# Layer 0 start-up: raw-input first projections scaled after the matmul, quadrant-packed norm statistics, earlier gpre load and Sqrt warm-up

A Trainium2 kernel in Tile, reviewed for correctness before it was run.

## The reference

~~~python
import math
import jax, jax.numpy as jnp
from jax import lax
import numpy as np
D_MODEL = 1024
BATCH = 1
SEQ = 1024
DEPTH = 2
DEC_BATCH = 8
DEC_SEQ = 4
PAST_LEN = 1024
PAGE_SIZE = 128
H_A = 4
DK_A = 32
DV_A = 64
RET_CHUNK = 128
RET_THETA = 10000.0
H_B = 8
KV_B = 2
G_B = H_B // KV_B
HD_B = 64
WINDOW = 128
ROPE_THETA = 500000.0
ROT_B = HD_B // 4
W_C = 256
POOL_WINDOWS = (2, 4, 8, 16)
N_POOL = 4
GC = W_C // N_POOL
POOL_HIST = 15
H_D = 4
DK_D = 64
DV_D = 64
HGRN_CHUNK = 16
W_A = H_A * DV_A
W_B = H_B * HD_B
W_D = H_D * DV_D
N_BRANCH = 4
BRANCH_WIDTHS = (W_A, W_B, W_C, W_D)
W_MIX = W_A + W_B + W_C + W_D
IN_WIDTHS = (
    H_A * DK_A, H_A * DK_A, W_A, W_A,
    H_B * HD_B, KV_B * HD_B, KV_B * HD_B, W_B,
    W_C, W_C,
    H_D * DK_D, H_D * DK_D, W_D, W_D,
    N_BRANCH * D_MODEL,
)
D_IN = sum(IN_WIDTHS)
EPS = 1e-6
kernel_name = "hybrid_gated_parallel_decoder_step"
def rms_norm(x, g=None):
    xf = x.astype(jnp.float32)
    y = xf * lax.rsqrt(jnp.mean(xf * xf, axis=-1, keepdims=True) + EPS)
    if g is not None:
        y = y * g.astype(jnp.float32)
    return y.astype(x.dtype)
def rope(x, pos, rot_dim, theta):
    half = rot_dim // 2
    inv = jnp.power(theta, -jnp.arange(half, dtype=jnp.float32) / half)
    ang = pos.astype(jnp.float32)[:, None] * inv[None, :]
    cos = jnp.cos(ang)[None, :, None, :]
    sin = jnp.sin(ang)[None, :, None, :]
    xf = x.astype(jnp.float32)
    x1 = xf[..., :half]
    x2 = xf[..., half:rot_dim]
    out = jnp.concatenate([x1 * cos - x2 * sin, x2 * cos + x1 * sin, xf[..., rot_dim:]], axis=-1)
    return out.astype(x.dtype)
def retention(q, k, v, s0):
    B, T, H, DK = q.shape
    DV = v.shape[-1]
    C = math.gcd(T, RET_CHUNK)
    n = T // C
    f32 = jnp.float32
    q = q.astype(f32).reshape(B, n, C, H, DK)
    k = k.astype(f32).reshape(B, n, C, H, DK)
    v = v.astype(f32).reshape(B, n, C, H, DV)
    lg = jnp.log1p(-jnp.power(2.0, -5.0 - jnp.arange(H, dtype=f32)))
    idx = jnp.arange(C, dtype=f32)
    rel = idx[:, None] - idx[None, :]
    dmask = jnp.where(rel[None] >= 0, jnp.exp(jnp.maximum(rel, 0.0)[None] * lg[:, None, None]), 0.0)
    scores = jnp.einsum('bnthd,bnshd->bnhts', q, k) * dmask[None, None]
    o = jnp.einsum('bnhts,bnshe->bnthe', scores, v)
    q_dec = q * jnp.exp((idx[:, None] + 1.0) * lg[None, :])[:, :, None]
    k_dec = k * jnp.exp((C - 1.0 - idx)[:, None] * lg[None, :])[:, :, None]
    kv = jnp.einsum('bnshd,bnshe->nbhde', k_dec, v)
    cdec = jnp.exp(C * lg)[None, :, None, None]
    def step(s, kv_n):
        return cdec * s + kv_n, s
    s_fin, s_starts = lax.scan(step, s0.astype(f32), kv)
    o = o + jnp.einsum('bnthd,nbhde->bnthe', q_dec, s_starts)
    return o.reshape(B, T, H, DV), s_fin
def hgrn2_scan(q, k, v, log_f, s0):
    B, T, H, DK = q.shape
    DV = v.shape[-1]
    C = math.gcd(T, HGRN_CHUNK)
    n = T // C
    f32 = jnp.float32
    q = q.astype(f32).reshape(B, n, C, H, DK)
    k = k.astype(f32).reshape(B, n, C, H, DK)
    v = v.astype(f32).reshape(B, n, C, H, DV)
    b = jnp.cumsum(log_f.astype(f32).reshape(B, n, C, H, DK), axis=2)
    causal = jnp.tril(jnp.ones((C, C), dtype=bool))
    diff = b[:, :, :, None] - b[:, :, None, :]
    w = jnp.exp(jnp.where(causal[None, None, :, :, None, None], diff, -jnp.inf))
    scores = jnp.einsum('bnthd,bntshd,bnshd->bnhts', q, w, k)
    o = jnp.einsum('bnhts,bnshe->bnthe', scores, v)
    b_last = b[:, :, -1]
    q_dec = q * jnp.exp(b)
    k_dec = k * jnp.exp(b_last[:, :, None] - b)
    kv = jnp.einsum('bnshd,bnshe->nbhde', k_dec, v)
    cdec = jnp.moveaxis(jnp.exp(b_last), 1, 0)[..., None]
    def step(s, xs):
        dec, kv_n = xs
        return dec * s + kv_n, s
    s_fin, s_starts = lax.scan(step, s0.astype(f32), (cdec, kv))
    o = o + jnp.einsum('bnthd,nbhde->bnthe', q_dec, s_starts)
    return o.reshape(B, T, H, DV), s_fin
def swa_sink_attention(q, k, v, k_buf, v_buf, sink, start):
    B, T = q.shape[:2]
    Bq = WINDOW if T % WINDOW == 0 else T
    nb = T // Bq
    L = WINDOW + Bq
    k_ext = jnp.concatenate([k_buf.astype(k.dtype), k], axis=1)
    v_ext = jnp.concatenate([v_buf.astype(v.dtype), v], axis=1)
    ctx = jnp.arange(nb)[:, None] * Bq + jnp.arange(L)[None, :]
    kb = k_ext[:, ctx].astype(jnp.float32)
    vb = v_ext[:, ctx].astype(jnp.float32)
    qb = q.astype(jnp.float32).reshape(B, nb, Bq, KV_B, G_B, HD_B)
    q_pos = start + jnp.arange(T).reshape(nb, Bq)
    k_pos = start - WINDOW + ctx
    dist = q_pos[:, :, None] - k_pos[:, None, :]
    mask = (dist >= 0) & (dist <= WINDOW) & (k_pos[:, None, :] >= 0)
    s = jnp.einsum('bnqkgd,bnlkd->bnkgql', qb, kb) * (HD_B ** -0.5)
    s = jnp.where(mask[None, :, None, None], s, -jnp.inf)
    sink_col = jnp.broadcast_to(sink.astype(jnp.float32).reshape(KV_B, G_B)[None, None, :, :, None, None],
                                s.shape[:-1] + (1,))
    p = jax.nn.softmax(jnp.concatenate([s, sink_col], axis=-1), axis=-1)[..., :-1]
    o = jnp.einsum('bnkgql,bnlkd->bnqkgd', p, vb)
    return o.reshape(B, T, H_B * HD_B), k_ext[:, -WINDOW:], v_ext[:, -WINDOW:]
def pool_mix(u, hist, w_pool, pool_scale, start):
    B, T, _ = u.shape
    ext_raw = jnp.concatenate([hist.astype(u.dtype), u], axis=1)
    ext = ext_raw.astype(jnp.float32)
    cs = jnp.concatenate([jnp.zeros((B, 1, W_C), jnp.float32), jnp.cumsum(ext, axis=1)], axis=1)
    end = cs[:, POOL_HIST + 1:]
    pos = start + jnp.arange(T)
    outs = []
    for g, w in enumerate(POOL_WINDOWS):
        sl = slice(g * GC, (g + 1) * GC)
        win = end[..., sl] - cs[:, POOL_HIST + 1 - w: POOL_HIST + 1 - w + T, sl]
        cnt = jnp.minimum(pos + 1, w).astype(jnp.float32)[None, :, None]
        outs.append(win / cnt)
    pooled = jnp.concatenate(outs, axis=-1) - u.astype(jnp.float32)
    mixed = jnp.einsum('btgc,gcd->btgd', pooled.reshape(B, T, N_POOL, GC),
                       w_pool.astype(jnp.float32)).reshape(B, T, W_C)
    return mixed * pool_scale.astype(jnp.float32), ext_raw[:, -POOL_HIST:]
def mixer_layer(x, start, s_ret, k_buf, v_buf, p_hist, s_hgrn, lb,
                w_in, w_branch, w_out, g_pre, g_post, sink, w_pool, pool_scale, g_hgrn):
    B, T, _ = x.shape
    dt = x.dtype
    h = rms_norm(x, g_pre)
    proj = h @ w_in
    split_idx = [int(i) for i in np.cumsum(IN_WIDTHS)[:-1]]
    (q_a, k_a, v_a, z_a, q_b, k_b, v_b, z_b, u_c, z_c,
     q_d, f_d, i_d, z_d, gl) = jnp.split(proj, split_idx, axis=-1)
    pos = start + jnp.arange(T)
    qa = rope(q_a.reshape(B, T, H_A, DK_A), pos, DK_A, RET_THETA)
    ka = rope(k_a.reshape(B, T, H_A, DK_A), pos, DK_A, RET_THETA) * (DK_A ** -0.5)
    o_a, s_ret_new = retention(qa, ka, v_a.reshape(B, T, H_A, DV_A), s_ret)
    y_a = (rms_norm(o_a).reshape(B, T, W_A) * jax.nn.silu(z_a.astype(jnp.float32))).astype(dt)
    qb = rope(q_b.reshape(B, T, H_B, HD_B), pos, ROT_B, ROPE_THETA)
    kb = rope(k_b.reshape(B, T, KV_B, HD_B), pos, ROT_B, ROPE_THETA)
    o_b, k_new, v_new = swa_sink_attention(qb, kb, v_b.reshape(B, T, KV_B, HD_B), k_buf, v_buf, sink, start)
    y_b = (o_b * jax.nn.silu(z_b.astype(jnp.float32))).astype(dt)
    o_c, p_new = pool_mix(u_c, p_hist, w_pool, pool_scale, start)
    y_c = (o_c * jax.nn.silu(z_c.astype(jnp.float32))).astype(dt)
    f = lb + (1.0 - lb) * jax.nn.sigmoid(f_d.astype(jnp.float32))
    o_d, s_hgrn_new = hgrn2_scan(jax.nn.silu(q_d.astype(jnp.float32)).reshape(B, T, H_D, DK_D),
                                 (1.0 - f).reshape(B, T, H_D, DK_D),
                                 i_d.reshape(B, T, H_D, DV_D),
                                 jnp.log(f).reshape(B, T, H_D, DK_D), s_hgrn)
    y_d = (rms_norm(o_d, g_hgrn.reshape(H_D, DV_D)).reshape(B, T, W_D)
           * jax.nn.silu(z_d.astype(jnp.float32))).astype(dt)
    gates = jax.nn.sigmoid(gl.reshape(B, T, N_BRANCH, D_MODEL))
    ys = (y_a, y_b, y_c, y_d)
    off = 0
    merged = None
    for i in range(N_BRANCH):
        wd = BRANCH_WIDTHS[i]
        term = gates[:, :, i] * (ys[i] @ w_branch[off:off + wd])
        merged = term if merged is None else merged + term
        off += wd
    out = merged @ w_out
    x_new = x + rms_norm(out, g_post)
    return (x_new, s_ret_new.astype(dt), k_new.astype(dt), v_new.astype(dt),
            p_new.astype(dt), s_hgrn_new.astype(dt))
def trunk(x, start, s_ret, k_buf, v_buf, p_hist, s_hgrn, lb,
          w_in, w_branch, w_out, g_pre, g_post, attn_sink, w_pool, pool_scale, g_hgrn):
    acc = ([], [], [], [], [])
    for l in range(DEPTH):
        x, *st = mixer_layer(x, start, s_ret[l], k_buf[l], v_buf[l], p_hist[l], s_hgrn[l], lb[l],
                             w_in[l], w_branch[l], w_out[l], g_pre[l], g_post[l], attn_sink[l],
                             w_pool[l], pool_scale[l], g_hgrn[l])
        for a, s in zip(acc, st):
            a.append(s)
    return (x, jnp.stack(acc[0]), jnp.stack(acc[1]), jnp.stack(acc[2]),
            jnp.stack(acc[3]), jnp.stack(acc[4]))
def setup_inputs(seed: int = 0) -> dict:
    key = jax.random.key(seed)
    ks = jax.random.split(key, 17)
    def nrm(k, shape, s):
        return jax.random.normal(k, shape, jnp.float32) * s
    return {
        "x_prompt": nrm(ks[0], (BATCH, SEQ, D_MODEL), 1.0),
        "x_sample": nrm(ks[1], (DEC_BATCH, DEC_SEQ, D_MODEL), 1.0),
        "state_ret": nrm(ks[2], (DEPTH, DEC_BATCH, H_A, DK_A, DV_A), 0.5),
        "cache_swa_k": nrm(ks[3], (DEPTH, DEC_BATCH, WINDOW, KV_B, HD_B), 1.0),
        "cache_swa_v": nrm(ks[4], (DEPTH, DEC_BATCH, WINDOW, KV_B, HD_B), 1.0),
        "state_pool": nrm(ks[5], (DEPTH, DEC_BATCH, POOL_HIST, W_C), 1.0),
        "state_hgrn": nrm(ks[6], (DEPTH, DEC_BATCH, H_D, DK_D, DV_D), 0.5),
        "w_in": nrm(ks[7], (DEPTH, D_MODEL, D_IN), D_MODEL ** -0.5),
        "w_branch": nrm(ks[8], (DEPTH, W_MIX, D_MODEL), (W_MIX // N_BRANCH) ** -0.5),
        "w_out": nrm(ks[9], (DEPTH, D_MODEL, D_MODEL), D_MODEL ** -0.5),
        "g_pre": 1.0 + nrm(ks[10], (DEPTH, D_MODEL), 0.1),
        "g_post": 1.0 + nrm(ks[11], (DEPTH, D_MODEL), 0.1),
        "attn_sink": nrm(ks[12], (DEPTH, H_B), 0.5),
        "w_pool": nrm(ks[13], (DEPTH, N_POOL, GC, GC), GC ** -0.5),
        "pool_scale": 1.0 + nrm(ks[14], (DEPTH, W_C), 0.1),
        "g_hgrn": 1.0 + nrm(ks[15], (DEPTH, W_D), 0.1),
        "lower_bounds": nrm(ks[16], (DEPTH, H_D * DK_D), 0.1),
    }
def reference(x_prompt, x_sample, state_ret, cache_swa_k, cache_swa_v, state_pool, state_hgrn,
              w_in, w_branch, w_out, g_pre, g_post, attn_sink, w_pool, pool_scale, g_hgrn,
              lower_bounds):
    lb = jnp.cumsum(jax.nn.softmax(lower_bounds.astype(jnp.float32), axis=0), axis=0)
    lb = lb - lb[0]
    dt = x_prompt.dtype
    y_p, r_p, k_p, v_p, pool_p, h_p = trunk(
        x_prompt, 0,
        jnp.zeros((DEPTH, BATCH, H_A, DK_A, DV_A), dt),
        jnp.zeros((DEPTH, BATCH, WINDOW, KV_B, HD_B), dt),
        jnp.zeros((DEPTH, BATCH, WINDOW, KV_B, HD_B), dt),
        jnp.zeros((DEPTH, BATCH, POOL_HIST, W_C), dt),
        jnp.zeros((DEPTH, BATCH, H_D, DK_D, DV_D), dt),
        lb, w_in, w_branch, w_out, g_pre, g_post, attn_sink, w_pool, pool_scale, g_hgrn)
    y_s, r_s, k_s, v_s, pool_s, h_s = trunk(
        x_sample, PAST_LEN, state_ret, cache_swa_k, cache_swa_v, state_pool, state_hgrn,
        lb, w_in, w_branch, w_out, g_pre, g_post, attn_sink, w_pool, pool_scale, g_hgrn)
    return (y_p, y_s, r_p, k_p, v_p, pool_p, h_p, r_s, k_s, v_s, pool_s, h_s)
_drawn_inputs = setup_inputs
def setup_inputs(seed=0):
    import zlib
    import numpy as np
    out = dict(_drawn_inputs(seed))
    spreads = {}
    factors = {'attn_sink': 8.0}
    for name, (base, spread) in spreads.items():
        noise = np.random.default_rng([zlib.crc32(name.encode()), seed]).standard_normal(out[name].shape)
        drawn = base * np.exp(spread * noise) if base else spread * noise
        out[name] = __import__('jax').numpy.asarray(drawn.astype(out[name].dtype))
    for name, factor in factors.items():
        out[name] = (out[name] * factor).astype(out[name].dtype)
    return out
~~~

## The kernel before

This version passed the check below.

Parts that the change does not touch are left out, as marked.

~~~python
import math
from contextlib import ExitStack
import numpy as np
import concourse.bass as bass
import concourse.tile as tile
from concourse import mybir
F32 = mybir.dt.float32
F32R = mybir.dt.float32r
U8 = mybir.dt.uint8
AF = mybir.ActivationFunctionType
ALU = mybir.AluOpType
AX = mybir.AxisListType
DEPTH = 2
DM = 1024
SEQ = 1024
NB = 8
NS = 4
T = SEQ + NB * NS
KT = DM // 128
CH = [(0, 400), (400, 400), (800, 256)]
EPS = 1e-6
NEG = -1e30
RD, RA, RB = 1.0, 0.8, 0.85
T_QD, T_FD, T_ID, T_UC, T_ZC, T_QA, T_KA, T_VA, T_ZD, T_QB, T_KB, T_VB, T_ZA, T_ZB, T_G = (
    0, 2, 4, 6, 8, 10, 11, 12, 14, 16, 20, 21, 22, 24, 28)
CV = (4, 4, 4, 4, 0, 0, 0, 0)
NX, XM = 2, (1, 4)
BR_NK = {"A": 2, "B": 4, "C": 2, "D": 2}
BR_OFF = {"A": 0, "B": 2, "C": 6, "D": 8}
BR_IDX = {"A": 0, "B": 1, "C": 2, "D": 3}
# ... lines 31 to 34 left out
def _build(ctx, tc, nc, I, O):
    cp = ctx.enter_context(tc.tile_pool(name="cp", bufs=1))
    vp = ctx.enter_context(tc.tile_pool(name="vp", bufs=17))
    np_ = ctx.enter_context(tc.tile_pool(name="np", bufs=5))
    wp = ctx.enter_context(tc.tile_pool(name="wp", bufs=10))
    hp = ctx.enter_context(tc.tile_pool(name="hp", bufs=12))
    wt = ctx.enter_context(tc.tile_pool(name="wt", bufs=2))
    sm = ctx.enter_context(tc.tile_pool(name="sm", bufs=14))
    pp = ctx.enter_context(tc.tile_pool(name="pp", bufs=3, space=bass.MemoryType.PSUM))
    pm = ctx.enter_context(tc.tile_pool(name="pm", bufs=5, space=bass.MemoryType.PSUM))
    dr = ctx.enter_context(tc.tile_pool(name="dr", bufs=1, space=bass.MemoryType.DRAM))
    def V(dt=F32, name="v"):
        return vp.tile([128, 2, T], dt, tag="v", name=name)
    def N(n=400, dt=F32, name="n"):
        return np_.tile([128, n], dt, tag="n", name=name)
    def W(shape=(128, 512), dt=F32, name="w"):
        return wp.tile(list(shape), dt, tag="w", name=name)
    def H(shape=(128, 256), dt=F32, name="h"):
        return hp.tile(list(shape), dt, tag="h", name=name)
    def S(n, name="s"):
        return sm.tile([128, n], F32, tag="s", name=name)
    def PP(shape, name="ps"):
        return pp.tile(list(shape), F32, tag="p", name=name)
    def PM(shape, name="pq"):
        return pm.tile(list(shape), F32, tag="m", name=name)
    mm = nc.tensor.matmul
    vec = nc.vector
    act = nc.scalar
    gp = nc.gpsimd
    dma = nc.sync.dma_start
    ident = cp.tile([128, 128], F32, name="ident")
    blk1 = cp.tile([128, 128], F32R, name="blk1")
    blk1f = blk1.bitcast(F32)
    one = cp.tile([128, 128], F32, name="one")
    eps = cp.tile([128, 1], F32, name="eps")
    lvm = cp.tile([128, 4, 64], U8, name="lvm")
    vec.memset(eps, EPS)
    vec.memset(one, 1.0)
    xv = [V(F32, "xv") for _ in range(4)]
    def load_x(c):
        c0, n = CH[c]
        for k in range(4):
            dma(xv[k][:, :, c0:c0 + n], I["x"][:, 2 * k:2 * k + 2, c0:c0 + n])
    load_x(2)
    def load_consts():
        dma(ident, I["ident"])
        lvf = W((128, 256), F32, "lvf")
        dma(lvf, I["lvm"].rearrange("p a b -> p (a b)"))
        vec.tensor_copy(lvm.rearrange("p a b -> p (a b)"), lvf)
        b0 = W((128, 128), F32, "b0")
        dma(b0, I["blk"])
        vec.tensor_copy(blk1, b0)
        dma(lbt, I["lower"])
        for p in range(2):
            mx = S(1, "lbm")
            vec.tensor_reduce(mx, lbt[:, p, :], axis=AX.X, op=ALU.max, negate=True)
            ex = S(DEPTH, "lbe")
            act.activation(ex, lbt[:, p, :], AF.Exp, bias=mx)
            su = S(1, "lbs")
            vec.tensor_reduce(su, ex, axis=AX.X, op=ALU.add)
            vec.reciprocal(su, su)
            vec.tensor_scalar(ex, ex, su, None, op0=ALU.mult)
            for l in range(1, DEPTH):
                vec.tensor_add(ex[:, l:l + 1], ex[:, l:l + 1], ex[:, l - 1:l])
            for l in range(DEPTH):
                vec.tensor_sub(lb[:, l, p:p + 1], ex[:, l:l + 1], ex[:, 0:1])
        vec.tensor_scalar(omlb, lb, -1.0, 1.0, op0=ALU.mult, op1=ALU.add)
        for t_, n_ in ((gpost, "gpost"), (psc, "psc"), (ghg, "ghg"), (sink, "sink"), (sinks, "sinks")):
            dma(t_, I[n_])
        dma(bm, I["bm"])
        yield
    lbt = cp.tile([128, 2, DEPTH], F32, name="lbt")
    lb = cp.tile([128, DEPTH, 2], F32, name="lb")
    omlb = cp.tile([128, DEPTH, 2], F32, name="omlb")
    gpre = cp.tile([128, DEPTH, KT], F32, name="gpre")
    gpost = cp.tile([128, DEPTH, KT], F32, name="gpost")
    psc = cp.tile([128, DEPTH, 2], F32, name="psc")
    ghg = cp.tile([128, DEPTH, 2], F32, name="ghg")
    sink = cp.tile([128, DEPTH, 8], F32, name="sink")
    sinks = cp.tile([128, DEPTH, 2], F32, name="sinks")
    dma(gpre, I["gpre"])
    bm = cp.tile([32, 8], F32, name="bm")
    xmid = dr.tile([128, KT, T], F32, name="xmid")
    oA = dr.tile([128, DEPTH, 2, T], F32, name="oA")
    wend = []
    weights = {}
    wseq, wpos, wnext = [], {}, [0]
    def plan_w(key, src, n):
        wpos[key] = len(wseq)
        wseq.append((key, src, n))
    def load_w(key, src, n):
        if n <= 512:
            raw, hi, lo = W((128, n), F32, "br"), W((128, n), F32R, "bh"), W((128, n), F32R, "bl")
        else:
            raw = wt.tile([128, n], F32, tag="r", name="wr", bufs=1)
            hi = wt.tile([128, n], F32R, tag="h", name="wh", bufs=2)
            lo = wt.tile([128, n], F32R, tag="l", name="wl", bufs=2)
        dma(raw, src)
        act.copy(hi, raw)
        vec.tensor_sub(lo, raw, hi.bitcast(F32))
        weights[key] = (hi.rearrange("p (k m) -> p k m", m=128), lo.rearrange("p (k m) -> p k m", m=128))
    def prefetch(n):
        while wnext[0] < min(n, wend[-1]):
            load_w(*wseq[wnext[0]])
            wnext[0] += 1
    def get_w(key):
        if key in wpos:
            prefetch(wpos[key] + 1)
        return weights.pop(key)
    def load_halves(hi, lo, src):
        for h in range(2):
            sl = slice(512 * h, 512 * h + 512)
            raw = W((128, 512), F32, "wor")
            dma(raw, src[:, sl])
            act.copy(hi[:, sl], raw)
            vec.tensor_sub(lo[:, sl], raw, hi[:, sl].bitcast(F32))
    def load_v(key, src):
        v = V(F32R, "wv").rearrange("p a b -> p (a b)")
        hi, lo = v[:, 0:1024], v[:, 1024:2048]
        load_halves(hi, lo, src)
        weights[key] = [x.rearrange("p (k m) -> p k m", m=128) for x in (hi, lo)]
    def mm3(ps, w, n, hi, lo, nk):
        whi, wlo = w
        for k in range(nk):
            mm(ps, whi[:, k, :], hi(k), start=(k == 0), stop=False)
            mm(ps, whi[:, k, :], lo(k), start=False, stop=False)
            mm(ps, wlo[:, k, :], hi(k), start=False, stop=(k == nk - 1))
    def split(dhi, dlo, src):
        act.copy(dhi, src)
        vec.tensor_sub(dlo, src, dhi.bitcast(F32))
    def rms_rstd(ssum, n):
        ps = PM((128, n), "msps")
        mm(ps, one, ssum, start=True, stop=True)
        act.activation(ssum, ps, AF.Sqrt, bias=eps, scale=1.0 / DM)
        vec.reciprocal(ssum, ssum)
    def norm_stats(n, xk, rs):
        ps = PM((128, n), "msps")
        for k in range(KT):
            sq = W((128, n), F32, "sq")
            act.activation(sq, xk(k), AF.Square)
            mm(ps, one, sq, start=(k == 0), stop=(k == KT - 1))
        yield
        act.activation(rs, ps, AF.Sqrt, bias=eps, scale=1.0 / DM)
        vec.reciprocal(rs, rs)
    def norm_apply(l, c, xk, rs, hT):
        c0, n = CH[c]
        for k in range(KT):
            xs = xk(k)
            (gp if k % 2 else vec).tensor_mul(xs, xs, rs)
            hi = hT[0][k // 2][:, k % 2, c0:c0 + n]
            lo = hT[1][k // 2][:, k % 2, c0:c0 + n]
            g = gpre[:, l, k:k + 1]
            act.activation(hi, xs, AF.Copy, scale=g)
            vec.scalar_tensor_tensor(lo, xs, g, hi.bitcast(F32), op0=ALU.mult, op1=ALU.subtract)
            if k % 2:
                yield
    def new_hT():
        return ([V(F32R, "hhi") for _ in range(4)], [V(F32R, "hlo") for _ in range(4)])
    def pack(n, count, dt, name):
        per = 2 * T // n
        out = []
        while count - len(out) >= per or (count - len(out)) * n > 512:
            t = V(dt, name).rearrange("p a b -> p (a b)")
            out += [t[:, i * n:(i + 1) * n] for i in range(min(per, count - len(out)))]
        while len(out) < count:
            out.append(W((128, n), dt, name))
        return out
    def kview(tiles, c0, n):
        return lambda k: tiles[k // 2][:, k % 2, c0:c0 + n]
    class Layer:
        pass
    def w_in_src(l, t):
        return I["w_in"][l, t]
    def w_br_src(l, i, m):
        o, k = BR_OFF[i], BR_NK[i]
        return I["w_br"][l, m][:, o * 128:(o + k) * 128]
    def swap_rope(raw, dst, tab, mask, n):
        sh = N(n, F32, "ropesh")
        vec.stream_shuffle(sh, raw, mask)
        gp.tensor_mul(sh, sh, tab[:, 1, :])
        vec.tensor_mul(dst, raw, tab[:, 0, :])
        vec.tensor_add(dst, dst, sh)
    MASK_A = [(i + 16) % 32 for i in range(32)]
    MASK_B = [8 + i for i in range(8)] + [i for i in range(8)] + list(range(16, 32))
    def head_norm(src, g):
        prev = None
        items = [(p, c0, n) for p in range(2) for c0, n in CH]
        for it in items + [None]:
            if prev is not None:
                (p, c0, n), sq, (qh, ql) = prev
                v = src[:, p, c0:c0 + n]
                ps = PM((128, n), "hn")
                mm(ps, blk1, qh, start=True, stop=False)
                mm(ps, blk1, ql, start=False, stop=True)
                act.activation(sq, ps, AF.Sqrt, bias=eps, scale=1.0 / 64)
                vec.reciprocal(sq, sq)
                if g is None:
                    vec.tensor_mul(v, v, sq)
                else:
                    vec.scalar_tensor_tensor(v, v, g[p], sq, op0=ALU.mult, op1=ALU.mult)
            if it is not None:
                p, c0, n = it
                sq = W((128, n), F32, "hsq")
                act.activation(sq, src[:, p, c0:c0 + n], AF.Square)
                qh, ql = W((128, n), F32R, "hqh"), W((128, n), F32R, "hql")
                act.copy(qh, sq)
                gp.tensor_sub(ql, sq, qh.bitcast(F32))
                prev = (it, sq, (qh, ql))
            yield
    def mix_D(l, Q, F, VT):
        SBD = H((128, 2, 128), F32, "SBD")
# ... lines 246 to 249 left out
        LV = (4, 8, 16, 32)
# ... lines 251 to 272 left out
        def delta_mm(prs, nb):
            out = []
            for prh, prl in prs:
                ps = PM((128, nb, 10), "dps")
                psf = ps.rearrange("p n s -> p (n s)")
                mm(psf, blk1, prh, start=True, stop=False)
                mm(psf, blk1, prl, start=False, stop=True)
                out.append(ps)
            return out
# ... lines 282 to 305 left out
        def prep1(j):
# ... lines 307 to 311 left out
            c.S = H((128, 2, 128), F32, "Sd")
            vec.tensor_scalar(c.K, c.F, -1.0, 1.0, op0=ALU.mult, op1=ALU.add)
            gp.tensor_copy(c.P, c.F)
            gp.memset(c.S, 1.0)
# ... lines 316 to 335 left out
        def scores(c):
            X = [PM((128, 4, 2, 64), f"X{i}") for i in range(2)]
            for li in range(4):
                for p in range(2):
                    for h2 in range(2):
                        sl = slice(64 * h2, 64 * h2 + 64)
                        mm(X[h2][:, li, p, :], c.Kl[li // 2][sl, li % 2, p, :], Ql[sl, li, p, :], start=True, stop=True)
            Y = [PM((128, 2, 64), f"Y{i}") for i in range(2)]
            for p in range(2):
                for h2 in range(2):
                    sl = slice(64 * h2, 64 * h2 + 64)
                    mm(Y[h2][0:64, p, :], c.L[sl, 1, p, :], c.L[sl, 0, p, :], start=True, stop=True)
            for h2 in range(2):
                act.copy(sc[0:64, :, h2, 64:128], Y[h2][0:64])
            for li, h in enumerate(LV):
                mk = lvm[:, li:li + 1, :].to_broadcast([128, 2, 64]).rearrange("p a (n f) -> p a n f", f=h)
                for h2 in range(2):
                    dst = sc[:, :, h2, :].rearrange("p a (n f) -> p a n f", f=2 * h)[:, :, :, h:2 * h]
                    vec.copy_predicated(dst, mk, X[h2][:, li].rearrange("p a (n f) -> p a n f", f=h))
            tp = PM((128, 2, 256), "tpD")
            for p in range(2):
# ... lines 357 to 360 left out
            c.kdn = H((128, 256), F32, "kdnD")
            act.copy(c.vn, tp[:, 0])
            act.copy(c.kdn, tp[:, 1])
        def outs(c):
            j = c.j
            ops = PM((128, 2, 128), "opsD")
            kvp = PM((128, 2, 64), "kvD")
            for p in range(2):
                for h2 in range(2):
                    a = p * 128 + 64 * h2
                    mm(kvp[64 * h2:64 * h2 + 64, p, :], c.kdn[:, a:a + 64], c.vn[:, a:a + 64], start=True, stop=True)
            for p in range(2):
                if j:
                    mm(ops[:, p, :], SBD[:, p, :], c.Q[:, p, :], start=True, stop=False)
                for h2 in range(2):
                    a = p * 128 + 64 * h2
                    mm(ops[64 * h2:64 * h2 + 64, p, :], c.vn[:, a:a + 64], sc[:, p, h2, :], start=(j == 0), stop=True)
            for p in range(2):
                for h2 in range(2):
                    sl = slice(64 * h2, 64 * h2 + 64)
                    if j:
                        vec.scalar_tensor_tensor(SBD[sl, p, sl], SBD[sl, p, sl], c.last[sl, p:p + 1], kvp[sl, p, :],
                                                 op0=ALU.mult, op1=ALU.add)
                    else:
                        vec.tensor_copy(SBD[sl, p, sl], kvp[sl, p, :])
# ... lines 386 to 415 left out
        K = H((128, 2, 32), F32, "Kd")
        P = H((128, 2, 32), F32, "Pd")
# ... lines 418 to 468 left out
    def mix_C(l, U, CX):
# ... lines 470 to 482 left out
        for t in range(2):
            X, Y = CX[:, 0, :], CX[:, 1, :]
# ... lines 485 to 490 left out
            xs, ys = H((128, 8, 20), F32, "xs"), H((128, 8, 20), F32, "ys")
            def dbl(dst, src, sh, sl):
                vec.tensor_add(dst[sl, sh:SEQ], src[sl, sh:SEQ], src[sl, 0:SEQ - sh])
                vec.tensor_copy(dst[sl, 0:sh], src[sl, 0:sh])
            def dbs(dst, src, sh, lo, sl):
                vec.tensor_add(dst[sl, :, lo:20], src[sl, :, lo:20], src[sl, :, lo - sh:20 - sh])
            a, lo_, hi_ = slice(0, 128), slice(0, 64), slice(64, 128)
# ... lines 498 to 525 left out
    def mix_A(l, QK, VT):
# ... lines 527 to 532 left out
        SBD = H((128, 256), F32, "SBDA")
# ... lines 534 to 685 left out
    def mix_B(l, QB, KV):
# ... lines 687 to 729 left out
        def trans(u):
            u.PT = []
            for hf in range(u.nk // 128):
# ... lines 733 to 735 left out
                PT = W((128, 512), F32, "PT")
# ... lines 737 to 803 left out
        for Sx, pn in Ss:
# ... lines 805 to 810 left out
            PTn = H((32, 2, 128), F32, "PTn")
            act.copy(PTc, tc_)
            vec.tensor_copy(PTn, tn)
            PTs.append((PTc, PTn))
        yield
        osp = PM((128, 2, 128), "osB")
        for kv in range(2):
            sl = slice(64 * kv, 64 * kv + 64)
            PTc, PTn = PTs[kv]
            for hf in range(2):
                mm(osp[sl, hf, :], vns[:, sl], PTn[:, hf, :], start=True, stop=False)
                for r in range(4):
                    b = 4 * hf + r
# ... lines 824 to 826 left out
        for r2 in range(2):
            for g in range(4):
                dst = QB[g // 2][:, g % 2, SEQ:T].rearrange("p (x r t) -> p x r t", r=2, t=4)
                vec.tensor_copy(dst[:, :, r2, :], ov[:, :, r2, g, r2, :])
        yield
    def list_gen(*gs):
# ... lines 833 to 848 left out
    def drain(g=None):
        while side and (g is None or g in side):
            step()
    def unit(L, w, consume, c):
        c0, n = CH[c]
        ps = PP((128, n), "pj")
        mm3(ps, w, n, kview(L.hT[0], c0, n), kview(L.hT[1], c0, n), KT)
        consume(ps, c0, n)
    def proj(L, l, t, consume, rate=1):
        w = get_w(("in", l, t))
        prefetch(wpos["in", l, t] + 2)
        for c in range(3):
            unit(L, w, consume, c)
            pump(rate)
    def run(g, n=None):
        k = 0
        for _ in g:
            k += 1
            if k == n:
                return
    def proj_first(L, l, ts, consumes, order, gens):
        ws = [get_w(("in", l, t)) for t in ts]
        for c in order:
            run(gens[c])
            for i, (w, f) in enumerate(zip(ws, consumes)):
                unit(L, w, f, c)
                for g in gens.get((c, i), ()):
                    run(g, 1)
        prefetch(wpos["in", l, T_QD] + 1)
    def z_phase(L, l, i, tbase, o_of, Y, rate):
        nk = BR_NK[i]
        for t in range(nk):
            def cons(ps, c0, n, t=t):
                sg = N(n, F32, "zsg")
                yh, yl = [y[t // 2][:, t % 2, c0:c0 + n] for y in Y]
                if i == "A":
                    act.activation(sg, ps, AF.Tanh, scale=0.5)
                    vec.scalar_tensor_tensor(sg, sg, 1.0, ps, op0=ALU.add, op1=ALU.mult)
                    gp.tensor_mul(sg, sg, o_of(t, c0, n))
                    act.activation(yh, sg, AF.Copy, scale=0.25)
                    vec.scalar_tensor_tensor(yl, sg, 0.25, yh.bitcast(F32), op0=ALU.mult, op1=ALU.subtract)
                else:
                    act.activation(sg, ps, AF.Sigmoid)
                    vec.tensor_mul(sg, ps, sg)
# ... lines 893 to 895 left out
    def gates(L, l, i, Y, first, last, rate, hook=None):
        nk = BR_NK[i]
        for m in range(KT):
            if first and m % 2 == 0:
                L.acc.append(V(F32, "acc"))
            acc = L.acc[m // 2][:, m % 2, :]
            t = T_G + 8 * BR_IDX[i] + m
            w = get_w(("in", l, t))
            prefetch(wpos["in", l, t] + 2)
            if hook and m == KT - 2:
                hook()
            if nk == 2:
                w, wb = [x[:, 0:KT] for x in w], [x[:, KT:KT + 2] for x in w]
            else:
                wb = get_w(("br", l, i, m))
                prefetch(wpos["br", l, i, m] + 3)
            for c0, n in CH:
                ps = PP((128, n), "gt")
                mm3(ps, w, n, kview(L.hT[0], c0, n), kview(L.hT[1], c0, n), KT)
                sg = N(n, F32, "gsg")
                if i == "A":
                    act.activation(sg, ps, AF.Tanh, scale=0.5)
                else:
                    act.activation(sg, ps, AF.Sigmoid)
                pb = PM((128, n), "gb")
                mm3(pb, wb, n, kview(Y[0], c0, n), kview(Y[1], c0, n), nk)
                a = acc[:, c0:c0 + n]
                if first:
                    vec.tensor_mul(a, pb, sg)
                else:
                    if i == "A":
                        vec.scalar_tensor_tensor(sg, sg, 1.0, pb, op0=ALU.add, op1=ALU.mult)
                    else:
                        vec.tensor_mul(sg, pb, sg)
                    if last:
                        vec.tensor_add(a, a, sg)
                    else:
                        gp.tensor_add(a, a, sg)
                pump(rate)
# ... lines 935 to 937 left out
    def plan(l):
        tiles = lambda t, n: [plan_w(("in", l, t + i), w_in_src(l, t + i), 1024) for i in range(n)]
        def g(i):
            for m in range(KT):
                t = T_G + 8 * BR_IDX[i] + m
                if BR_NK[i] == 2:
                    plan_w(("in", l, t), I["w_g" + i][l, m], 1280)
                else:
                    tiles(t, 1)
                    plan_w(("br", l, i, m), I["w_brB"][l, m], 512)
        tiles(T_UC, 2)
        tiles(T_QD, 4)
        for t in range(NX, 2):
            tiles(T_ID + t, 1)
        tiles(T_ZC, 2)
        g("C")
# ... lines 954 to 961 left out
    XADD = ((0, 1) * 4, (0, 1) * 4, (0, 1) * 4)
    def post(l, c, outs, ssum, stats, xt):
        last = l == DEPTH - 1
        c0, n = CH[c]
        rms_rstd(ssum, n)
        yield
        s2 = None if last else N(n, F32, "ssum")
        for m in range(KT):
            vec.scalar_tensor_tensor(outs[m], outs[m], gpost[:, l, m:m + 1], ssum, op0=ALU.mult, op1=ALU.mult)
            (vec if XADD[c][m] else gp).tensor_add(outs[m], outs[m], xt[m])
            dma((O["y"] if last else xmid)[:, m, c0:c0 + n], outs[m])
            if not last:
                if m == 0:
                    act.activation(s2, outs[m], AF.Square)
                else:
                    sq = N(n, F32, "sq")
                    act.activation(sq, outs[m], AF.Square)
                    vec.tensor_add(s2, s2, sq)
            if m % 2:
                yield
        if not last:
            rms_rstd(s2, n)
            stats[c] = s2
    def layer(l, hT, order, gens):
        L = Layer()
        L.hT = hT
        L.acc = []
        def c_qd(t):
            def f(ps, c0, n):
                sg = N(n, F32, "qsg")
                act.activation(sg, ps, AF.Sigmoid)
                vec.tensor_mul(Q[:, t, c0:c0 + n], ps, sg)
            return f
        def c_fd(t):
            def f(ps, c0, n):
                sg = N(n, F32, "fsg")
                act.activation(sg, ps, AF.Sigmoid)
                vec.tensor_scalar(F[:, t, c0:c0 + n], sg, omlb[:, l, t:t + 1], lb[:, l, t:t + 1],
                                  op0=ALU.mult, op1=ALU.add)
            return f
        def c_copy(dst):
            def f(ps, c0, n):
                act.copy(dst[:, c0:c0 + n], ps)
            return f
        def c_rope(dst, tab, mask, scale=None):
            def f(ps, c0, n):
                raw = N(n, F32, "roperaw")
                act.activation(raw, ps, AF.Copy, scale=1.0 if scale is None else scale)
                swap_rope(raw, dst[:, c0:c0 + n], tab[:, :, c0:c0 + n], mask, n)
            return f
        def load_oA(t, c0, n):
            o = N(n, F32, "oAl")
            dma(o, oA[:, l, t, c0:c0 + n])
            return o
        U, VD = V(F32, "U"), V(F32, "VD")
        proj_first(L, l, [T_UC, T_UC + 1, T_ID, T_ID + 1][:2 + NX],
                   [c_copy(x[:, t, :]) for x in (U, VD) for t in range(2)][:2 + NX], order, gens)
        CX = V(F32, "CX")
        gC = mix_C(l, U, CX)
        side.append(gC)
        Q, F = V(F32, "Q"), V(F32, "F")
        for t in range(2):
            proj(L, l, T_QD + t, c_qd(t))
        for t in range(2):
            proj(L, l, T_FD + t, c_fd(t))
        for t in range(NX, 2):
            proj(L, l, T_ID + t, c_copy(VD[:, t, :]))
        drain()
        side.append(mix_D(l, Q, F, VD))
        Y = newY(2)
        z_phase(L, l, "C", T_ZC, lambda t, c0, n: U[:, t, c0:c0 + n], Y, RD)
        gates(L, l, "C", Y, True, False, RD)
        tabA = V(F32, "tabA")
        dma(tabA, I["ropeA"])
        QK, VA = V(F32, "QK"), V(F32, "VA")
        proj(L, l, T_QA, c_rope(QK[:, 0, :], tabA, MASK_A))
        proj(L, l, T_KA, c_rope(QK[:, 1, :], tabA, MASK_A))
        for t in range(2):
            proj(L, l, T_VA + t, c_copy(VA[:, t, :]))
        drain()
        side.append(mix_A(l, QK, VA))
        Y = newY(2)
        z_phase(L, l, "D", T_ZD, lambda t, c0, n: VD[:, t, c0:c0 + n], Y, RA)
        gates(L, l, "D", Y, False, False, RA)
        drain()
        tabB = V(F32, "tabB")
        dma(tabB, I["ropeB"])
        QB, KV = [V(F32, "QB0"), V(F32, "QB1")], V(F32, "KV")
        for g in range(4):
            proj(L, l, T_QB + g, c_rope(QB[g // 2][:, g % 2, :], tabB, MASK_B, scale=0.125))
        proj(L, l, T_KB, c_rope(KV[:, 0, :], tabB, MASK_B))
        proj(L, l, T_VB, c_copy(KV[:, 1, :]))
        side.append(mix_B(l, QB, KV))
        Y = newY(2)
# ... lines 1056 to 1058 left out
        Y = newY(4)
        z_phase(L, l, "B", T_ZB, lambda t, c0, n: QB[t // 2][:, t % 2, c0:c0 + n], Y, 1)
        gates(L, l, "B", Y, False, True, 1, lambda: load_v(("out", l, 0), I["w_out"][l, 0]))
        mT = []
        def conv(c):
            c0, n = CH[c]
            parts = pack(n, 2 * KT, F32R, "mT")
            mT.append((parts[0::2], parts[1::2]))
            for m in range(KT):
                split(parts[2 * m], parts[2 * m + 1], L.acc[m // 2][:, m % 2, c0:c0 + n])
                yield
        last = l == DEPTH - 1
        run(conv(0))
        stats, posts = {}, {}
        allouts = []
        nh = None if last else new_hT()
        def app(c):
            yield from norm_apply(l + 1, c, lambda k: allouts[c][k], stats[c], nh)
        ov0 = V(F32, "outv").rearrange("p a b -> p (a b)")
        conv12 = (0 for pair in zip(conv(1), conv(2)) for _ in pair)
        apps = {c: app(c) for c in range(3)}
        xts = []
        for c, (c0, n) in enumerate(CH):
            ssum = N(n, F32, "ossum")
            oms = ov0 if c == 0 else V(F32, "outv").rearrange("p a b -> p (a b)") if c == 1 else None
            outs = []
            allouts.append(outs)
            for m in range(KT):
                if c == 0 and m + 1 < KT:
                    load_v(("out", l, m + 1), I["w_out"][l, m + 1])
                ps = PP((128, n), "ot")
                mm3(ps, weights["out", l, m], n, mT[c][0].__getitem__, mT[c][1].__getitem__, KT)
                if c < 2 and m < 5:
                    om = oms[:, m * n:(m + 1) * n]
                elif c < 2:
                    om = W((128, n), F32, "om")
                else:
                    om = H((128, n), F32, "om")
                act.copy(om, ps)
                if m == 0:
                    act.activation(ssum, ps, AF.Square)
                else:
                    sq = N(n, F32, "osq")
                    act.activation(sq, ps, AF.Square)
                    vec.tensor_add(ssum, ssum, sq)
                outs.append(om)
                if c == 0:
                    run(conv12, CV[m])
                elif 0 < m < 6 or (m == 6 and c == 1):
                    run(posts[c - 1], 1)
                if c == 2 and m % 2 and not last:
                    run(apps[0], 1)
                if c == 2 and m in XM[:NX] and not last:
                    t = T_ID + XM.index(m)
                    load_v(("in", l + 1, t), w_in_src(l + 1, t))
            if c == 0 and not last:
                wend.append(len(wseq))
                prefetch(wpos["in", l + 1, T_UC] + 2)
            xsrc = I["x"] if l == 0 else xmid[:, :, :]
            xt = []
            while len(xt) < KT:
                k = len(xt)
                g = min(2 * T // n, KT - k)
                t = V(F32, "xt").rearrange("p a b -> p (a b)")[:, 0:g * n].rearrange("p (k n) -> p k n", n=n)
                dma(t, xsrc[:, k:k + g, c0:c0 + n])
                xt += [t[:, i, :] for i in range(g)]
            posts[c] = post(l, c, outs, ssum, stats, xt)
        if last:
            run(posts[1])
            run(posts[2])
            return None, None, None
        gens = {0: apps[0], 1: apps[1], 2: apps[2],
                (0, 0): [posts[1], posts[2]], (1, 0): [posts[2]] * 4, (1, NX): [posts[2]]}
        return nh, (0, 1, 2), gens
    for l in range(DEPTH):
        plan(l)
        if l == 0:
            wend.append(len(wseq))
    hT = new_hT()
    order = (2, 0, 1)
    xk = lambda c: (lambda k: xv[k // 2][:, k % 2, CH[c][0]:CH[c][0] + CH[c][1]])
    rs = {c: W((128, CH[c][1]), F32, "rs") for c in order}
    st = {c: norm_stats(CH[c][1], xk(c), rs[c]) for c in order}
    gens = {c: norm_apply(0, c, xk(c), rs[c], hT) for c in order}
    run(st[2])
    prefetch(1)
    load_x(0)
    run(st[0], 1)
    run(gens[2])
    prefetch(2)
    run(st[0])
    load_x(1)
    for t in range(NX):
        load_v(("in", 0, T_ID + t), w_in_src(0, T_ID + t))
    gens[2, 1] = [st[1]] * 2
    gens[1, 1] = [load_consts()]
    for l in range(DEPTH):
        hT, order, gens = layer(l, hT, order, gens)
    drain()
def _constants():
    f = np.float32
    C = {}
    C["ident"] = np.eye(128, dtype=f)
    blk = np.kron(np.eye(2), np.ones((64, 64)))
    C["blk"] = blk.astype(f)
    pos = np.concatenate([np.arange(SEQ), np.tile(SEQ + np.arange(NS), NB)]).astype(f)
    def rope_tab(theta, half, d_of):
        inv = np.power(f(theta), -np.arange(half, dtype=f) / f(half)).astype(f)
        tab = np.zeros((128, 2, T), f)
        for p in range(128):
            d = d_of(p)
            if d < 2 * half:
                ang = (pos * inv[d % half]).astype(f).astype(np.float64)
                tab[p, 0] = np.cos(ang)
                tab[p, 1] = np.sin(ang) * (-1.0 if d < half else 1.0)
            else:
                tab[p, 0] = 1.0
        return tab
    C["ropeA"] = rope_tab(10000.0, 16, lambda p: p % 32)
    C["ropeB"] = rope_tab(500000.0, 8, lambda p: p % 64)
    lg = np.log1p(-np.power(2.0, -5.0 - np.arange(4))).astype(np.float64)
    sc = 32.0 ** -0.5
    i = np.arange(128)
    rel = i[None, :] - i[:, None]
    C["dmA"] = np.stack([np.where(rel >= 0, np.exp(np.maximum(rel, 0) * g) * sc, 0.0) for g in lg], 1).astype(f)
    hd = np.repeat(np.arange(4), 32)
    qdec = np.exp((i[None, :] + 1.0) * lg[hd][:, None])
    kdec = np.exp((127.0 - i[:, None]) * lg[hd][None, :]) * sc
    C["qkdec"] = np.stack([qdec, kdec], 1).astype(f)
    C["cdA"] = np.stack([np.exp(128 * lg[hd]), np.exp(4 * lg[hd])], 1).astype(f)
    n = np.arange(32)
    b, t = n // 4, n % 4
# ... lines 1191 to 1228 left out
def prepare(inp):
    g = {k: np.asarray(v) for k, v in inp.items()}
    A = dict(_constants())
    cols, rows = _columns()
    x = np.concatenate([g["x_prompt"].reshape(SEQ, DM), g["x_sample"].reshape(NB * NS, DM)], 0)
    A["x"] = x.T.reshape(KT, 128, T).transpose(1, 0, 2)
    w = g["w_in"][:, :, cols].reshape(DEPTH, KT, 128, 60, 128)
    wi = w.transpose(0, 3, 2, 1, 4).reshape(DEPTH, 60, 128, 1024)
    w = g["w_branch"][:, rows, :].reshape(DEPTH, 10, 128, KT, 128)
    wb = w.transpose(0, 3, 2, 1, 4).reshape(DEPTH, KT, 128, 1280)
    A["w_in"] = wi
    for i, nk in BR_NK.items():
        b = wb[..., 128 * BR_OFF[i]:128 * (BR_OFF[i] + nk)]
        if nk == 2:
            t = T_G + 8 * BR_IDX[i]
            A["w_g" + i] = np.concatenate([wi[:, t:t + KT], b], -1)
        else:
            A["w_brB"] = b
    w = g["w_out"].reshape(DEPTH, KT, 128, KT, 128)
    A["w_out"] = w.transpose(0, 3, 2, 1, 4).reshape(DEPTH, KT, 128, 1024)
    for n, k in (("gpre", "g_pre"), ("gpost", "g_post"), ("psc", "pool_scale"), ("ghg", "g_hgrn")):
        v = g[k]
        A[n] = v.reshape(DEPTH, -1, 128).transpose(2, 0, 1)
# ... lines 1252 to 1262 left out
OUTS = {
    "y": (128, KT, T),
    "ret_p": (DEPTH, 128, 64),
    "k_p": (DEPTH, 128, 128),
# ... lines 1267 to 1276 left out
def finish(r):
    y = r["y"].transpose(1, 0, 2).reshape(DM, T).T
    c = np.ascontiguousarray
    out = [y[:SEQ].reshape(1, SEQ, DM), y[SEQ:].reshape(NB, NS, DM)]
    out.append(r["ret_p"].reshape(DEPTH, 1, 4, 32, 64))
    out.append(r["k_p"].reshape(DEPTH, 1, 2, 64, 128).transpose(0, 1, 4, 2, 3))
# ... lines 1283 to 1292 left out
def kernel(**inputs):
# ... lines 1294 to 1297 left out
    I = {k: nc.dram_tensor("in_" + k, v.shape, mybir.dt.from_np(v.dtype), kind="ExternalInput").ap()
         for k, v in arrays.items()}
    O = {k: nc.dram_tensor("out_" + k, s, F32, kind="ExternalOutput").ap() for k, s in OUTS.items()}
    with tile.TileContext(nc) as tc:
        build(tc, nc, I, O)
    r = _run(nc, [{"in_" + k: v for k, v in arrays.items()}], core_ids=[0])
    return finish({k: np.asarray(r.results[0]["out_" + k]) for k in OUTS})
~~~

## The change

The change shortens the start of layer 0 by letting the TensorEngine begin projecting before the RMS statistics are ready. For chunks 2 and 0, `raw_apply` splits x·g_pre without the norm factor, and the projection result is multiplied by the reciprocal RMS when it leaves PSUM. Normalised activations are written over the raw ones afterwards for the later projections. The statistics sum squares in four 32-partition strips of one PSUM tile and fold them with a second ones-matmul, while the gpre load and a Sqrt table load move to the front.

~~~diff
--- before.py
+++ after.py
@@ -67,10 +67,13 @@
     blk1f = blk1.bitcast(F32)
     one = cp.tile([128, 128], F32, name="one")
     eps = cp.tile([128, 1], F32, name="eps")
     lvm = cp.tile([128, 4, 64], U8, name="lvm")
+    gpre = cp.tile([128, DEPTH, KT], F32, name="gpre")
+    dma(gpre, I["gpre"])
     vec.memset(eps, EPS)
     vec.memset(one, 1.0)
+    act.activation(S(1, "warm"), eps, AF.Sqrt)
     xv = [V(F32, "xv") for _ in range(4)]
     def load_x(c):
         c0, n = CH[c]
         for k in range(4):
@@ -105,15 +108,13 @@
         yield
     lbt = cp.tile([128, 2, DEPTH], F32, name="lbt")
     lb = cp.tile([128, DEPTH, 2], F32, name="lb")
     omlb = cp.tile([128, DEPTH, 2], F32, name="omlb")
-    gpre = cp.tile([128, DEPTH, KT], F32, name="gpre")
     gpost = cp.tile([128, DEPTH, KT], F32, name="gpost")
     psc = cp.tile([128, DEPTH, 2], F32, name="psc")
     ghg = cp.tile([128, DEPTH, 2], F32, name="ghg")
     sink = cp.tile([128, DEPTH, 8], F32, name="sink")
     sinks = cp.tile([128, DEPTH, 2], F32, name="sinks")
-    dma(gpre, I["gpre"])
     bm = cp.tile([32, 8], F32, name="bm")
     xmid = dr.tile([128, KT, T], F32, name="xmid")
     oA = dr.tile([128, DEPTH, 2, T], F32, name="oA")
     wend = []
@@ -166,16 +167,34 @@
         ps = PM((128, n), "msps")
         mm(ps, one, ssum, start=True, stop=True)
         act.activation(ssum, ps, AF.Sqrt, bias=eps, scale=1.0 / DM)
         vec.reciprocal(ssum, ssum)
+    def raw_apply(c, xk, hT):
+        c0, n = CH[c]
+        for k in range(KT):
+            hi = hT[0][k // 2][:, k % 2, c0:c0 + n]
+            lo = hT[1][k // 2][:, k % 2, c0:c0 + n]
+            g = gpre[:, 0, k:k + 1]
+            act.activation(hi, xk(k), AF.Copy, scale=g)
+            vec.scalar_tensor_tensor(lo, xk(k), g, hi.bitcast(F32), op0=ALU.mult, op1=ALU.subtract)
     def norm_stats(n, xk, rs):
+        per = 2 * T // n
+        v = V(F32, "sqv").rearrange("p a b -> p (a b)")
+        sqs = [v[:, i * n:(i + 1) * n] for i in range(min(per, KT))]
+        sqs += [W((128, n), F32, "sq") for _ in range(KT - len(sqs))]
+        for k in range(KT):
+            act.activation(sqs[k], xk(k), AF.Square)
+        yield
         ps = PM((128, n), "msps")
         for k in range(KT):
-            sq = W((128, n), F32, "sq")
-            act.activation(sq, xk(k), AF.Square)
-            mm(ps, one, sq, start=(k == 0), stop=(k == KT - 1))
-        yield
-        act.activation(rs, ps, AF.Sqrt, bias=eps, scale=1.0 / DM)
+            q = slice(32 * (k % 4), 32 * (k % 4) + 32)
+            mm(ps[q], one[:, q], sqs[k], start=(k < 4), stop=(k >= 4))
+        part = N(n, F32, "mspart")
+        act.copy(part, ps)
+        yield
+        ps = PM((128, n), "mssum")
+        mm(ps, one, part, start=True, stop=True)
+        act.activation(rs, ps, AF.Sqrt, bias=eps, scale=1.0 / (32 * DM))
         vec.reciprocal(rs, rs)
     def norm_apply(l, c, xk, rs, hT):
         c0, n = CH[c]
         for k in range(KT):
@@ -1013,10 +1032,13 @@
             o = N(n, F32, "oAl")
             dma(o, oA[:, l, t, c0:c0 + n])
             return o
         U, VD = V(F32, "U"), V(F32, "VD")
-        proj_first(L, l, [T_UC, T_UC + 1, T_ID, T_ID + 1][:2 + NX],
-                   [c_copy(x[:, t, :]) for x in (U, VD) for t in range(2)][:2 + NX], order, gens)
+        if l == 0:
+            first0(L, U, VD)
+        else:
+            proj_first(L, l, [T_UC, T_UC + 1, T_ID, T_ID + 1][:2 + NX],
+                       [c_copy(x[:, t, :]) for x in (U, VD) for t in range(2)][:2 + NX], order, gens)
         CX = V(F32, "CX")
         gC = mix_C(l, U, CX)
         side.append(gC)
         Q, F = V(F32, "Q"), V(F32, "F")
@@ -1134,25 +1156,60 @@
         plan(l)
         if l == 0:
             wend.append(len(wseq))
     hT = new_hT()
-    order = (2, 0, 1)
+    order = gens = None
     xk = lambda c: (lambda k: xv[k // 2][:, k % 2, CH[c][0]:CH[c][0] + CH[c][1]])
-    rs = {c: W((128, CH[c][1]), F32, "rs") for c in order}
-    st = {c: norm_stats(CH[c][1], xk(c), rs[c]) for c in order}
-    gens = {c: norm_apply(0, c, xk(c), rs[c], hT) for c in order}
-    run(st[2])
-    prefetch(1)
-    load_x(0)
-    run(st[0], 1)
-    run(gens[2])
-    prefetch(2)
-    run(st[0])
-    load_x(1)
-    for t in range(NX):
-        load_v(("in", 0, T_ID + t), w_in_src(0, T_ID + t))
-    gens[2, 1] = [st[1]] * 2
-    gens[1, 1] = [load_consts()]
+    rs = {c: W((128, CH[c][1]), F32, "rs") for c in (2, 0, 1)}
+    st = {c: norm_stats(CH[c][1], xk(c), rs[c]) for c in (2, 0, 1)}
+    na = {c: norm_apply(0, c, xk(c), rs[c], hT) for c in (2, 0, 1)}
+    def first0(L, U, VD):
+        raw_apply(2, xk(2), hT)
+        prefetch(1)
+        run(st[2], 1)
+        for t in range(NX):
+            load_v(("in", 0, T_ID + t), w_in_src(0, T_ID + t))
+        prefetch(2)
+        load_x(0)
+        load_x(1)
+        ws = [get_w(("in", 0, t)) for t in (T_UC, T_ID, T_ID + 1, T_UC + 1)]
+        dst = (U[:, 0, :], VD[:, 0, :], VD[:, 1, :], U[:, 1, :])
+        def scaled(i, c):
+            def f(ps, c0, n):
+                vec.tensor_mul(dst[i][:, c0:c0 + n], ps, rs[c])
+            return f
+        def plain(i):
+            def f(ps, c0, n):
+                act.copy(dst[i][:, c0:c0 + n], ps)
+            return f
+        unit(L, ws[0], scaled(0, 2), 2)
+        run(st[2], 1)
+        unit(L, ws[1], scaled(1, 2), 2)
+        run(st[2])
+        raw_apply(0, xk(0), hT)
+        unit(L, ws[2], scaled(2, 2), 2)
+        run(st[0], 1)
+        unit(L, ws[3], scaled(3, 2), 2)
+        run(st[0], 1)
+        unit(L, ws[0], scaled(0, 0), 0)
+        run(st[0])
+        run(st[1], 2)
+        unit(L, ws[1], scaled(1, 0), 0)
+        run(st[1])
+        run(na[1], 2)
+        unit(L, ws[2], scaled(2, 0), 0)
+        run(na[1])
+        unit(L, ws[3], scaled(3, 0), 0)
+        run(na[0], 2)
+        unit(L, ws[0], plain(0), 1)
+        run(na[0])
+        unit(L, ws[1], plain(1), 1)
+        run(load_consts())
+        run(na[2], 2)
+        unit(L, ws[2], plain(2), 1)
+        run(na[2])
+        unit(L, ws[3], plain(3), 1)
+        prefetch(wpos["in", 0, T_QD] + 1)
     for l in range(DEPTH):
         hT, order, gens = layer(l, hT, order, gens)
     drain()
 def _constants():
~~~

## The check

The check is the build for the chip, then a run in the instruction-level simulator with its race detector on. The run must end, and the outputs must be finite and agree with the reference within bounds. The ways it can end:

A. it passes
B. a data race: two accesses to the same memory (SBUF, PSUM or DRAM) that nothing orders, a PSUM bank conflict among them
C. a semaphore race: a wait that different increments can meet, or an increment or clear that is not ordered with a wait and can change what the wait sees
D. deadlock or hang: instructions wait on each other for ever, whether the build finds the cycle, the simulator stops, or the run times out
E. NaN or inf turns up in an output or on the way
F. wrong values: finite, but they differ from the reference by more than the check allows
G. a read of memory that was never written or still holds another tile's data, or an access out of bounds
H. the build refuses the kernel: no space, an operand or instruction that the hardware rules do not allow, or a check of the builder such as low-precision accumulation
I. the chip stops the program with an error

## The review, before the run

**Order of `rs` (least trust).** `unit` calls `consume(ps, c0, n)` directly after `mm3`. With `scaled(i, c)` that call immediately issues `vec.tensor_mul(dst[i][:, c0:c0 + n], ps, rs[c])`. Tile derives its dependencies from issue order, so `rs[c]` must already have been written at that point.

`norm_stats` has two yields and therefore three segments:
- Segment one issues the squares.
- Segment two issues the strip matmuls and `act.copy(part, ps)`.
- Segment three issues `act.activation(rs, ps, AF.Sqrt, ...)` and the reciprocal.

Only segment three writes `rs`.

Tracing `first0` for chunk 2:
- The first `run(st[2], 1)` stops after the squares.
- `unit(L, ws[0], scaled(0, 2), 2)` reads `rs[2]`, which has no writer yet.
- The second `run(st[2], 1)` stops after `part`.
- `unit(L, ws[1], scaled(1, 2), 2)` reads `rs[2]`, still with no writer.
- `run(st[2])` finally writes `rs[2]`.

Chunk 0 repeats the pattern. Two `run(st[0], 1)` calls reach the second yield, and `unit(L, ws[0], scaled(0, 0), 0)` reads `rs[0]`. The writing `run(st[0])` is the next line.

That makes three multiplies that read a tile before its first write. Reordering cannot rescue them. The later write becomes a write-after-read on the multiply, so it must follow it.

`rs` is a plain `W((128, n))` tile with no memset and no alias to written data. Its slot is assigned only at the first write. The read therefore has no valid bytes behind it: either the slot was never written or it still belongs to an earlier `W` tile such as `wor`. No line closes this.

**V slots (17).** In first-write order there are `xv` 4, `hT` 8, `sqv` for chunk 2, two `wv` weights, `U` and `VD`, which is exactly 17. The next `sqv` (chunk 0) needs the chunk 2 one back. That one's last readers are the strip matmuls in segment two, issued before it. The chunk 1 `sqv` likewise follows chunk 0's segment two. No cycle found.

**W slots (10).** Chunk 2 has n=256 and per=8, so its squares need no W tile. At n=400, per=5 and three squares go to W. With up to three `rs` and the short-lived `wor` tiles this fits.

**PSUM strips.** `mm(ps[q], one[:, q], sqs[k], start=(k < 4), stop=(k >= 4))` puts k and k+4 in the same quadrant, and the four quadrants are disjoint. The Trainium skill's PSUM page says a start clears only the bank × quadrants that the matmul writes, so the four open groups do not clear each other. Output partition and column tile agree at 32j.

**Statistics numerics.** Each of the 32 rows of a strip holds the same sum, so `one` over 128 partitions gives 32 times the total. The scale `1.0 / (32 * DM)` is right.

**Raw factor.** (x·g)·W·rs equals (x·rs·g)·W, since rs varies only by column. `ps` and `rs[c]` have the same shape.

**Overwriting hT and xv.** `na[0]` is run after all four chunk 0 units and `na[2]` after all four chunk 2 units. Chunk 1 is normalised before its `plain` units. `raw_apply` and the squares read `xv` before `norm_apply` scales it in place. Safe.

**Weights.** `T_UC` and `T_UC + 1` are positions 0 and 1 and use the two `wt` buffers. The `T_ID` weights come from `load_v`. `ws` and `dst` are permuted identically. Safe.

**Other moves.** `gpre` is loaded before `raw_apply`. `warm` reads `eps` after its memset. `load_consts` runs before any use of `lb`, `psc` or the masks. Layer 1 keeps `proj_first`. Safe.

If the tool lets the premature read run, the result is NaN. If the scheduler handles a slotless read differently, the failure could appear as a build refusal or a stall.

Chances: A 3%, B 2%, C 1%, D 7%, E 12%, F 3%, G 62%, H 9%, I 1%.

Forecast: G

## The result

The version read memory that it had not written, or went out of bounds.

~~~text
RuntimeError: Attempt to read data for sbuf tensor rs_124 (id: 34) accessed memory that's uninitialized
~~~

## The repair

A later version passed the same check. Against the failing version:

~~~diff
--- before.py
+++ after.py
@@ -862,22 +862,24 @@
                 side.pop(0)
     def pump(rate=1.0):
         phase[0] += rate
         while phase[0] >= 1.0:
             step()
             phase[0] -= 1.0
     def drain(g=None):
         while side and (g is None or g in side):
             step()
-    def unit(L, w, consume, c):
+    def unit(L, w, consume, c, later=False):
         c0, n = CH[c]
         ps = PP((128, n), "pj")
         mm3(ps, w, n, kview(L.hT[0], c0, n), kview(L.hT[1], c0, n), KT)
+        if later:
+            return lambda: consume(ps, c0, n)
         consume(ps, c0, n)
     def proj(L, l, t, consume, rate=1):
         w = get_w(("in", l, t))
         prefetch(wpos["in", l, t] + 2)
         for c in range(3):
             unit(L, w, consume, c)
             pump(rate)
     def run(g, n=None):
         k = 0
@@ -1175,29 +1177,32 @@
         dst = (U[:, 0, :], VD[:, 0, :], VD[:, 1, :], U[:, 1, :])
         def scaled(i, c):
             def f(ps, c0, n):
                 vec.tensor_mul(dst[i][:, c0:c0 + n], ps, rs[c])
             return f
         def plain(i):
             def f(ps, c0, n):
                 act.copy(dst[i][:, c0:c0 + n], ps)
             return f
-        unit(L, ws[0], scaled(0, 2), 2)
+        u0 = unit(L, ws[0], scaled(0, 2), 2, later=True)
         run(st[2], 1)
-        unit(L, ws[1], scaled(1, 2), 2)
+        u1 = unit(L, ws[1], scaled(1, 2), 2, later=True)
         run(st[2])
+        u0()
+        u1()
         raw_apply(0, xk(0), hT)
         unit(L, ws[2], scaled(2, 2), 2)
         run(st[0], 1)
         unit(L, ws[3], scaled(3, 2), 2)
         run(st[0], 1)
-        unit(L, ws[0], scaled(0, 0), 0)
+        u0 = unit(L, ws[0], scaled(0, 0), 0, later=True)
         run(st[0])
+        u0()
         run(st[1], 2)
         unit(L, ws[1], scaled(1, 0), 0)
         run(st[1])
         run(na[1], 2)
         unit(L, ws[2], scaled(2, 0), 0)
         run(na[1])
         unit(L, ws[3], scaled(3, 0), 0)
         run(na[0], 2)
         unit(L, ws[0], plain(0), 1)
~~~

## Which parts matter

Each of these was run through the same check:

- only the part of the repair at lines 871 to 871 (from `def unit(L, w, consume, c):`) of the failing version: read memory that it had not written, or went out of bounds, as before
- the repair without its part at lines 1184 to 1188 (from `unit(L, ws[0], scaled(0, 2), 2)`) of the failing version: read memory that it had not written, or went out of bounds, as before
- the repair without its part at lines 1193 to 1195 (from `unit(L, ws[0], scaled(0, 0), 0)`) of the failing version: read memory that it had not written, or went out of bounds, as before

## Why

The fault is the point in program order at which three multiplies are issued. `unit` issues its matmuls and then calls `consume(ps, c0, n)` at once. With `scaled(i, c)` as the consumer, that call issues `vec.tensor_mul(dst[i][:, c0:c0 + n], ps, rs[c])`.

The only writers of `rs[c]` in `norm_stats` are `act.activation(rs, ps, AF.Sqrt, bias=eps, scale=1.0 / (32 * DM))` and the reciprocal after it. The rewritten generator has two `yield` lines, so it runs in three segments, and these writers are in the third.

For chunk 2 the order in `first0` is:
- the first `run(st[2], 1)` issues the squares;
- `unit(L, ws[0], scaled(0, 2), 2)` issues a multiply that reads `rs[2]`;
- the second `run(st[2], 1)` issues the strip matmuls and `act.copy(part, ps)`;
- `unit(L, ws[1], scaled(1, 2), 2)` issues a second multiply that reads `rs[2]`;
- `run(st[2])` writes `rs[2]` for the first time.

For chunk 0, two calls of `run(st[0], 1)` stop at the second `yield`. Then `unit(L, ws[0], scaled(0, 0), 0)` reads `rs[0]`, and the writing `run(st[0])` is on the next line.

Tile takes data dependencies from the order in which the code issues accesses. A read issued before any write has no writer to wait for, and the later write must follow that read. Scheduling therefore cannot turn the pair round. The simulator reports the result as a read of `rs_124` that "accessed memory that's uninitialized".

The repair adds `later` to `unit`. With `later=True` the matmuls are issued in the same place, but the multiply is returned as a closure. `u0()` and `u1()` are called after `run(st[2])`, and the chunk 0 `u0()` is called after `run(st[0])`. Each multiply now follows the write of its factor, so Tile can order the two. This cures the fault and does not hide it: nothing is filled with a placeholder, and the multiply reads the real factor.

Holding results back also fits in PSUM. At most two `PP` tiles wait at a time out of three buffers, and `norm_stats` takes its PSUM from `PM`.

The part runs agree. The new signature alone fails as before, since no call passes `later`. The repair without the chunk 2 part fails, and so does the repair without the chunk 0 part. So leaving either chunk's part unrepaired is enough to fail. The two chunk 2 multiplies sit in one part, so neither was tested alone (not run).

The strip-packed statistics, the factor 32 in the scale, `raw_apply`, the earlier `gpre` load and the Sqrt warm-up stand unchanged in the version that passed. None of them had to change; the second `yield` that came with the strip statistics matters in that it puts the write of `rs` one step later.

The evidence does not settle whether `rs_124` is the tile of chunk 2 or of chunk 0. The part runs give only their outcome class, without a message. Nor is it shown how the early read got an address before the tile's first write.

## On a chip

By the code it would do harm: each of the three multiplies is ordered ahead of the write of `rs[c]`, so columns 800 to 1055 of `U[:, 0, :]` and `VD[:, 0, :]` and columns 0 to 399 of `U[:, 0, :]` would be scaled by whatever bytes lay there. Nothing shown says what those bytes would hold or that a chip would report it, and it was not run there.

## The review in hindsight

The forecast was right, and so was the cause. The deciding step was counting the segments: "`norm_stats` has two yields and therefore three segments", and "Only segment three writes `rs`". Setting each `run(st[c], 1)` beside the `unit` calls then gave the three early multiplies, two for chunk 2 and one for chunk 0. Those are exactly the three call sites the repair defers.

Closing the escape route also mattered: the later write "becomes a write-after-read on the multiply", so the scheduler could not rescue the order.

The review left two possibilities for the bytes, never written or still owned by an earlier `W` tile. The tool's message names uninitialised memory. The parts it cleared, such as the PSUM strips, the factor of 32 and the overwriting of `hT`, all remain in the version that passed.

## What to carry to other kernels

When work is split into generators that are stepped by hand, number the segments between yields and note which segment first writes each tile. Then walk the caller line by line and check that every reader is issued after that segment has run. When a matmul is issued ahead of an operand that its consumer needs, check that the consumer is issued after that operand's write. When one such site is found, check every repetition of the pattern, since here leaving either chunk's part out of the repair kept the kernel failing.
